# A change to a kernel

A Trainium2 kernel in raw Bass. Each change is traced through the code before it is run; then its result is given, and at the end why.

## The inputs

From the reference program:

~~~python
D_MODEL = 2048
BATCH = 1
SEQ = 256
DEPTH = 1
POOL_WIDTH = D_MODEL // 2
POOL_WINDOWS = (2, 4, 8, 16)
N_POOL_GROUPS = len(POOL_WINDOWS)
POOL_GROUP = POOL_WIDTH // N_POOL_GROUPS
N_Q_HEADS = 16
N_KV_HEADS = 4
GROUP = N_Q_HEADS // N_KV_HEADS
HEAD_DIM = D_MODEL // N_Q_HEADS
NSA_WIDTH = N_Q_HEADS * HEAD_DIM
KV_WIDTH = N_KV_HEADS * HEAD_DIM
CMP_BLOCK = 32
CMP_STRIDE = 16
CMP_HIDDEN = 2 * HEAD_DIM
SEL_BLOCK = 64
N_SEL = 16
WINDOW = 512
Q_BLOCK = 128
ROPE_THETA = 10000.0
EPS = 1e-6
NEG = -1e30
FORCE = 1e6
N_BRANCHES = 2
IN_SPLITS = (POOL_WIDTH, POOL_WIDTH, NSA_WIDTH, KV_WIDTH, KV_WIDTH, KV_WIDTH, KV_WIDTH,
             KV_WIDTH, KV_WIDTH, NSA_WIDTH, 3 * N_Q_HEADS)
D_IN = sum(IN_SPLITS)
HEAD_DIM_2 = 128
N_HEADS_A = D_MODEL // 256
N_KV_A = max(1, N_HEADS_A // 4)
N_HEADS_B = D_MODEL // 256
GRID_W = 64
NA_ROWS = 8
NA_COLS = 16
ROPE_AXIS_DIM = HEAD_DIM_2 // 2
D_FF = -(-(8 * D_MODEL) // (3 * 256)) * 256
NORM_EPS = 1e-6
def setup_inputs(seed=0):
    out = dict(first_inputs(seed))
    for name, value in second_inputs(seed + 1).items():
        if name != "x":
            out[name + "_2"] = value
    return out
def setup_inputs(seed=0):
    import zlib
    import numpy as np
    out = dict(_drawn_inputs(seed))
    spreads = {}
    factors = {'cmp_pe_k': 8.0,
     'cmp_w1_k': 3.286,
     'cmp_w2_k': 3.148,
     'cmp_pe_v': 7.384,
     'b_merge': 8.0,
     'b_ada_2': 3.214,
     'norm1_w_2': 8.0,
     'q_norm_w_2': 8.0,
     'k_norm_w_2': 8.0,
     'nat_rpb_2': 8.0,
     'norm2_w_2': 3.652}
    for name, (base, spread) in spreads.items():
        noise = np.random.default_rng([zlib.crc32(name.encode()), seed]).standard_normal(out[name].shape)
        drawn = base * np.exp(spread * noise) if base else spread * noise
        out[name] = __import__('jax').numpy.asarray(drawn.astype(out[name].dtype))
    for name, factor in factors.items():
        out[name] = (out[name] * factor).astype(out[name].dtype)
    return out
~~~

## The kernel

This version passes the check below. Parts that the changes do not touch are left out, as marked.

~~~python
from contextlib import ExitStack, contextmanager
import numpy as np
import concourse.bass as bass
from concourse import mybir
ALU = mybir.AluOpType
ACT = mybir.ActivationFunctionType
AX = mybir.AxisListType
F32 = mybir.dt.float32
F32R = mybir.dt.float32r
P = 128
S = 256
TB = S // P
D = 2048
KT = D // P
NC = 512
TW = 1024
RING = 4
ADA_RING = 3
N_CONSTS = 9
EPS = 1e-6
NEG = -1e30
HD = 128
HALF = HD // 2
SCALE = HD ** -0.5
POOL_W = 1024
WINDOWS = (2, 4, 8, 16)
POOL_G = POOL_W // len(WINDOWS)
NQ, NKV = 16, 4
CMP_BLOCK, CMP_STRIDE = 32, 16
N_CMP = (S - CMP_BLOCK) // CMP_STRIDE + 1
CMP_ROWS = NKV * N_CMP
CMP_H = 2 * HD
# ... lines 33 to 43 left out
T_Q = T_K // 4
# ... lines 45 to 76 left out
class At:
    def __init__(self, base, per=0, i=None):
        self.base, self.per, self.i = base, per, i
    def __add__(self, k):
        return At(self.base + k, self.per, self.i)
    @property
    def n(self):
        return self.base if self.i is None else self.per * self.i + self.base
    def slot(self, ring):
        assert self.per % ring == 0
        return self.base % ring
    def lap(self, ring, scale):
        c = (self.base // ring + 1) * scale
        return c if self.i is None else (self.per // ring * scale) * self.i + c
# ... lines 91 to 105 left out
def build(nc, t):
    ctx = ExitStack()
    with ctx:
# ... lines 109 to 121 left out
        raw = at("raw", 0, [P, RING, TW])
        w_hi = at("w_hi", 16 * K, [P, RING, TW], F32R)
        w_lo = at("w_lo", 32 * K, [P, RING, TW], F32R)
# ... lines 125 to 153 left out
        sums = const("sums", [P, TB, 2, 4])
# ... lines 155 to 165 left out
        ADA = 89 * K
# ... lines 167 to 169 left out
        g12 = at("g12", ADA, [P, 2, 4, NC])
        R = ADA + 20 * K
        SC = R + 72 * K
# ... lines 173 to 180 left out
        x1 = at("x1", R + 40 * K, [P, 4, TB, NC])
# ... lines 182 to 193 left out
        acc = at("acc", R + 8 * K, [P, 4, TB, NC])
# ... lines 195 to 212 left out
        squares = at("squares", SC + 16 * K, [P, 2, NC])
# ... lines 214 to 249 left out
        ps = ctx.enter_context(nc.psum_tensor("ps", [P, 8, NC], F32))
        def pair(g):
            k = g.slot(2)
            return ps[:, 2 * k:2 * k + 2, :]
        raw_landed = [sem(f"raw_landed{k}") for k in range(RING)]
        hi_done, lo_done, tile_used = sem("hi_done"), sem("lo_done"), sem("tile_used")
# ... lines 256 to 262 left out
        first_in, zeros_in, x0_in, raw0_in = sem("first_in"), sem("zeros_in"), sem("x0_in"), sem("raw0_in")
        half0_hi, half0_lo = sem("half0_hi"), sem("half0_lo")
# ... lines 265 to 267 left out
        t_hi = sem("t_hi")
        proj_in = sem("proj_in")
        dve_chain, act_chain = sem("dve_chain"), sem("act_chain")
# ... lines 271 to 284 left out
        block_done, x_sum, xw_ready, sq_done = sem("block_done"), sem("x_sum"), sem("xw_ready"), sem("sq_done")
# ... lines 286 to 329 left out
        TH, n = {}, 0
# ... lines 331 to 335 left out
        SUM0, SQ0 = {"norm2": 0, "norm3": 5, "tail": 10}, {"norm2": 8, "norm3": 24, "tail": 32}
# ... lines 337 to 377 left out
        def _(pool):
# ... lines 379 to 495 left out
            pool.wait_ge(tile_used, T0["out2"])
            pool.dma_start(scale2_b[:], row(4)).then_inc(scale_rows, 16)
            pool.wait_ge(tile_used, T0["out2"] + T_K)
            pool.dma_start(shift2_b[:], row(3)).then_inc(shift_rows, 16)
            pool.wait_ge(tile_used, T0["ff_first"])
# ... lines 501 to 503 left out
            pool.wait_ge(tile_used, T0["ff_first"] + 2 * T_K)
# ... lines 505 to 511 left out
            pool.dma_start(g12[:, 1], row(5)).then_inc(g_in, 16)
        @block.scalar
        def _(act):
            chain = Count(act_chain)
            def link(ins):
                chain.on(ins)
                act.wait_ge(act_chain, chain.n)
            def split(k):
                act.wait_ge(raw_landed[k.slot(RING)], k.lap(RING, 16))
                if not (k.i is None and k.base < RING):
                    act.wait_ge(tile_used, (k + (1 - RING)).n)
                if k.i is None and k.base == T0["gbr"]:
                    act.wait_ge(kb_sum, 2)
                    act.activation(wg[:, :, 0, :], raw_gates(k), ACT.Copy).then_inc(hi_done, 1)
                    return
                act.activation(w_hi[:, k.slot(RING), :], raw[:, k.slot(RING), :], ACT.Copy).then_inc(hi_done, 1)
# ... lines 528 to 531 left out
            def split_aside(name, k, n):
                act.wait_ge(raw_landed[k.slot(RING)], k.lap(RING, 16))
                act.activation(extra[name][n][0][:], raw[:, k.slot(RING), :], ACT.Copy).then_inc(hi_done, 1)
            def split_after(k, used):
                act.wait_ge(raw_landed[k.slot(RING)], k.lap(RING, 16))
                act.wait_ge(tile_used, used)
                act.activation(w_hi[:, k.slot(RING), :], raw[:, k.slot(RING), :], ACT.Copy).then_inc(hi_done, 1)
            def t_copy(r, dst, src=None):
                act.wait_ge(t_done, (r + 1).n)
                act.activation(dst, ps[:, 4 + r.slot(2), :] if src is None else src, ACT.Copy).then_inc(t_free, 1)
            squared = [0]
            def square(c, tb, x):
                n = squared[0]
                if n >= 2:
                    act.wait_ge(sq_done, n - 1)
                squared[0] += 1
                act.activation(squares[:, n % 2], x[:, c, tb, :], ACT.Square,
                               accum_out=sums[:, tb, int(x is xw), c:c + 1]).then_inc(sq_done, 1)
            def chunk_squares(name, c):
                act.wait_ge(x_sum, SUM0[name] + c + 1)
# ... lines 552 to 557 left out
            def last_squares(name, tb):
                act.wait_ge(x_sum, SUM0[name] + 3 + tb + 1)
# ... lines 560 to 567 left out
            def across(name, kp):
                def round_hi(q):
                    c, tb = ROUNDS[q]
                    act.wait_ge(t_done, TG[name] + q + 1)
                    act.activation(a_hi[:, 4 * c:4 * c + 4, tb * P:(tb + 1) * P],
                                   ps[:, 4 + q % 4, :].rearrange("p (k s) -> p k s", k=4), ACT.Copy).then_inc(t_hi, 1)
# ... lines 574 to 592 left out
            def attention(a, i, g, tg, k):
# ... lines 594 to 599 left out
                def from_halves(dst, c, f):
# ... lines 601 to 603 left out
                    act.wait_ge(tile_used, (k + (c + 1) * T_K).n)
# ... lines 605 to 629 left out
                if nsa_:
# ... lines 631 to 633 left out
                    act.activation(vcg[0:PC_V], vc[:, i, :].bitcast(F32), ACT.Copy).then_inc(a.v_ready, 1)
                between = {"nsa": 2, "gqa": 0, "na": 1}[a.kind]
                fill(a.fill[0] - between)
                for h in range(2):
                    if nsa_:
                        act.wait_ge(t_done, (r + 1).n)
                        act.activation(q_hi[:, 2 * h:2 * h + 2, :], ps[:, 4 + r.slot(2), :], ACT.Copy).then_inc(qk_hi, 1)
# ... lines 641 to 659 left out
                for j in range(nu + 1):
# ... lines 661 to 672 left out
                    if j < nu:
                        w = a.keys(a.units[j][0])
                        act.wait_ge(a.max_ready, (u0 + j + 1).n)
                        for row in range(4):
                            e = act.activation(prob[:, j % 2, row, 0:w], score(row, w), ACT.Exp,
                                               bias=nms[:, row:row + 1], scale=1.0 if na_ else SCALE,
                                               accum_out=den[:, row:row + 1])
# ... lines 680 to 683 left out
                        act.sem_inc(a.exp_done, 1)
# ... lines 685 to 691 left out
                    if j:
                        tb, h0 = a.units[j - 1]
                        if nsa_:
                            act.wait_ge(a.o_ready, (u0 + j).n)
                            act.activation(y_hi[:, i, h0:h0 + 2, tb * P:(tb + 1) * P],
                                           ot[:].rearrange("p (h s) -> p h s", h=2), ACT.Copy)\
                                .then_inc(a.y_hi_done, 1)
                        else:
                            act.wait_ge(a.pv_done, (u0 + j + 1).n)
                            dst = yb_hi if na_ else ya_hi
                            act.activation(dst[:, i, :, tb * P:(tb + 1) * P],
                                           ps[:, 6, :].rearrange("p (h s) -> p h s", h=4),
                                           ACT.Copy).then_inc(a.y_hi_done, 1)
# ... lines 705 to 707 left out
                assert fill.at == a.chunks * T_K
            for a in (nsa, gqa, na):
                act.sem_inc(a.exp_done, 1)
                act.sem_inc(a.y_hi_done, 1)
                act.sem_inc(a.aux_free, 1)
            act.sem_inc(half_free, 1)
            act.sem_inc(half2_free, 1)
            x_first = t["x"].rearrange("(b p) n -> p b n", b=TB)
            act.dma_start(x0[:, 0, :, 0:S], x_first[:, :, 0:S]).then_inc(x0_in, 16)
            act.dma_start(x0[:, 0, :, S:NC], x_first[:, :, S:NC]).then_inc(x_in[0], 16)
            act.wait_ge(t_free, 2)
            act.activation(warm[:], cmx[:], ACT.Copy)
            act.wait_ge(first_in, 16)
            for r in range(8):
                if r:
                    split(At(r))
                act.wait_ge(t_done, TG["norm1"] + r + 1)
                for m in range(2):
                    k = 2 * r + m
                    hi = act.activation(a_hi[:, k, :], ps[:, 4 + r % 2, m * S:(m + 1) * S], ACT.Copy, scale=n1T[:, k:k + 1])
                hi.then_inc(t_hi, 1)
                if r == 0:
                    act.wait_ge(raw0_in, 16)
                    act.activation(w_hi[:, 0, 0:NC], raw[:, 0, 0:NC], ACT.Copy).then_inc(half0_hi, 1)
                    act.wait_ge(raw_landed[0], 16)
                    act.activation(w_hi[:, 0, NC:TW], raw[:, 0, NC:TW], ACT.Copy).then_inc(hi_done, 1)
                    act.wait_ge(x_in[0], 16)
                square(r // 2, r % 2, x0)
            split(At(8))
            split(At(9))
            act.wait_ge(norm_var, 1)
            act.activation(rstd[:, :], rstd[:, :], ACT.Sqrt).then_inc(norm_std, 1)
            split(At(10))
            split(At(11))
            act.wait_ge(rstd_ready, 1)
            def evict(c, g, f):
                act.activation(proj[:, c, 0], pair(g)[:, 0], f, scale=rstd[:, 0:1])
                act.activation(proj[:, c, 1], pair(g)[:, 1], f, scale=rstd[:, 1:2]).then_inc(acc_free, 1)
            def project(name, c, n=0):
                steps(At(T0[name] + n * T_K), T_K)
                evict(c, At(G0[name] + n), ACT.Copy)
            def hidden(n):
                k, name = At(T0[("cmp_k_vw", "cmp_v_q1")[n]]), ("cmp_k", "cmp_v")[n]
                steps(k, 2 * T_K - 2)
                act.wait_ge(tile_used, (k + (2 * T_K - 2)).n)
                act.activation(hdn[:], pair(At(G0[name]))[0:2 * CMP_ROWS, 0, 0:CMP_H], ACT.Copy).then_inc(acc_free, 1)
                act.wait_ge(acc_free, G0[name] + 1 + 2)
                act.sem_inc(hdn_ready, 1)
# ... lines 756 to 780 left out
            act.activation(kb[:, :, 0, :], kbf[:], ACT.Copy).then_inc(kb_hi_done, 1)
# ... lines 782 to 785 left out
            act.wait_ge(tile_used, T0["cmp_k_vw"] + 2 * T_K)
            act.activation(kb[:, :, 0, :], kbf[:], ACT.Copy).then_inc(kb_hi_done, 1)
            steps(At(T0["gbr"]), 1)
            act.wait_ge(tile_used, T0["gbr"] + 1)
            act.activation(gbT[:], pair(At(G0["gbr"]))[0:6 * NQ, 0, 0:S], ACT.Copy).then_inc(acc_free, 1)
# ... lines 791 to 801 left out
            act.activation(vc[:], ps[0:PC_V, 5, :].rearrange("p (h d) -> p h d", h=NKV), ACT.Copy).then_inc(vc_hi, 1)
# ... lines 803 to 811 left out
            act.sem_inc(gates_out, 16)
            with turns(act, nsa.groups, chain, len(nsa.units) + 3) as i:
                attention(nsa, i, At(0, 1, i), At(TG["nsa"], nsa.tg, i), At(T0["nsa"], 3 * T_K, i))
            def rows_copy(n, rows):
# ... lines 816 to 818 left out
                act.activation(rowsT[0:rows, :], ps[0:rows, 7, 0:P], ACT.Copy).then_inc(rows_ready, 1)
            def merged_hi(name, q):
# ... lines 821 to 823 left out
                act.activation(a_hi[:, 4 * c:4 * c + 4, tb * P:(tb + 1) * P],
                               ps[:, 4 + r % 2, :].rearrange("p (k s) -> p k s", k=4), ACT.Copy).then_inc(t_hi, 1)
            def pool_hi(r):
                act.wait_ge(t_done, TG["pool"] + r + 1)
                act.activation(yp_hi[:, 2 * r:2 * r + 2, :], ps[:, 4 + (TG["pool"] + r) % 2, :], ACT.Copy).then_inc(t_hi, 1)
            k = T0["merge1"]
            steps(At(k), 2)
            for r in range(4):
                act.wait_ge(po_done, r + 1)
                act.activation(poT[:, 2 * r:2 * r + 2, :], ps[:, 4 + r, :], ACT.Copy).then_inc(po_copied, 1)
# ... lines 834 to 897 left out
            def act_hi(j, dst):
                for r in range(2):
                    tr = At(TG["ff"] + r + 2 * j.base, 2 * j.per, j.i)
                    act.wait_ge(t_done, (tr + 1).n)
                    act.activation(dst[:, 2 * r:2 * r + 2, :], ps[:, 4 + tr.slot(2), :], ACT.Copy).then_inc(t_hi, 1)
# ... lines 903 to 917 left out
            with act.Fori(1, FC - 1) as j:
                ff_chunk(At(T0["ff"] - per, per, j), At(G0["ff"] - 6, 6, j), At(0, 1, j))
                steps(At(T0["ff"] - per + 2 * T_K, per, j), 4 * T_Q)
# ... lines 921 to 923 left out
            steps(k + 2 * T_K, T_Q)
            act_hi(At(FC - 1), f2_hi)
            steps(k + (2 * T_K + T_Q), 7 * T_Q)
            act.activation(warm[:], ident[:, 0:2], ACT.Sqrt)
            def finish(tb):
                act.wait_ge(inv_ready, tb + 1)
                for c in range(2):
                    act.wait_ge(fin_ready, c + 1)
                    act.activation(xn[:, c, tb, :], acc[:, c, tb, :], ACT.Copy, scale=inv_rms[:, tb, 0:1])\
                        .then_inc(act_out, 1)
                for c in range(2):
                    act.wait_ge(act_out, 2 * tb + c + 1)
                    act.dma_start(t["out"][tb * P:(tb + 1) * P, c * NC:(c + 1) * NC], xn[:, c, tb, :])\
                        .then_inc(out_done, 16)
            for c in range(2):
                act.wait_ge(x_sum, SUM0["tail"] + c + 1)
                for tb in range(TB):
                    square(c, tb, x1)
            for tb in range(TB):
                for c in range(2, 4):
                    act.wait_ge(x_sum, SUM0["tail"] + 2 * tb + c + 1)
                    square(c, tb, x1)
                std("tail", tb)
                finish(tb)
        @block.vector
        def _(dve):
            chain = Count(dve_chain)
            def link(ins):
                chain.on(ins)
                dve.wait_ge(dve_chain, chain.n)
            def split(k):
                dve.wait_ge(hi_done, (k + 1).n)
                if k.i is None and k.base == T0["gbr"]:
                    dve.tensor_tensor(wg[:, :, 1, :], raw_gates(k), wg[:, :, 0, :].bitcast(F32), ALU.subtract)\
                        .then_inc(lo_done, 1)
                    return
                dve.tensor_tensor(w_lo[:, k.slot(RING), :], raw[:, k.slot(RING), :],
                                  w_hi[:, k.slot(RING), :].bitcast(F32), ALU.subtract).then_inc(lo_done, 1)
            def split_aside(name, k, n):
                dve.wait_ge(hi_done, (k + 1).n)
                hi, lo = extra[name][n]
                dve.tensor_tensor(lo[:], raw[:, k.slot(RING), :], hi[:].bitcast(F32), ALU.subtract).then_inc(lo_done, 1)
            def modulation(k, m):
                dve.wait_ge(ada_landed[k.slot(ADA_RING)], k.lap(ADA_RING, 16))
                a = ada[:, k.slot(ADA_RING), :]
                half = k.base % 2
                assert k.per % 2 == 0
                dve.tensor_tensor_reduce(out=a, in0=a, in1=cb[:, half * TW:(half + 1) * TW], scale=1.0, scalar=0.0,
                                         op0=ALU.mult, op1=ALU.add, accum_out=mod_part[:, m:m + 1])\
                    .then_inc(ada_used, 1)
            def modulation2(k, m, tiles, c):
                dve.wait_ge(ada2_landed[k.slot(2)], k.lap(2, 16))
                a, half = tiles[:, k.slot(2), :], k.base % 2
                dve.tensor_tensor_reduce(out=a, in0=a, in1=c[:, half * TW:(half + 1) * TW], scale=1.0, scalar=0.0,
                                         op0=ALU.mult, op1=ALU.add, accum_out=mod_part[:, m:m + 1])\
# ... lines 979 to 991 left out
            def rope(src, dst, tmp, trig, bcast, done=None):
# ... lines 993 to 997 left out
                last = dve.tensor_tensor(dst[1], tmp[2], tmp[3], ALU.add)
# ... lines 999 to 1001 left out
                else:
                    last.then_inc(done, 1)
# ... lines 1004 to 1007 left out
            def attention(a, i, g, k, ada0=None, kept=None):
# ... lines 1009 to 1013 left out
                def merge_gate(c):
                    if nsa_ and c:
# ... lines 1016 to 1019 left out
                        dve.scalar_tensor_tensor(out=gst1[:, 0], in0=ps[:, 0, :], scalar=rstd[:, 0:1], in1=bias_c[:],
                                                 op0=ALU.mult, op1=ALU.add).then_inc(half_free, 1)
                        dve.wait_ge(tile_used, (k + (c + 1) * T_K).n)
                        dve.scalar_tensor_tensor(out=gst1[:, 1], in0=ps[:, 1, :], scalar=rstd[:, 1:2], in1=bias_c[:],
                                                 op0=ALU.mult, op1=ALU.add).then_inc(half2_free, 1)
                        dve.wait_ge(half_free, (hc + c + 2).n)
                        dve.wait_ge(half2_free, (hc + c + 2).n)
                        dve.sem_inc(gate_sum, 1)
                fill = Fill(k, lambda x: split(x + RING), merge_gate)
                if nsa_:
# ... lines 1030 to 1042 left out
                    for h in range(2):
                        dve.wait_ge(qk_hi, (parts + (h + 1)).n)
                        dve.tensor_tensor(q_lo[:, 2 * h:2 * h + 2, :],
                                          ps[:, 4 + (TG["nsa"] + h) % 2, :].rearrange("p (h s) -> p h s", h=2),
                                          q_hi[:, 2 * h:2 * h + 2, :].bitcast(F32), ALU.subtract).then_inc(t_free, 1)
                    dve.wait_ge(qk_hi, (parts + 3).n)
                    dve.tensor_tensor(k_lo[:], ps[:, 7, 0:2 * S].rearrange("p (b s) -> p b s", b=2),
                                      kT1[:].bitcast(F32), ALU.subtract).then_inc(a.aux_free, 1)
# ... lines 1051 to 1060 left out
                for j in range(nu + 1):
                    if j < nu:
# ... lines 1063 to 1083 left out
                        if na_:
                            dve.sem_inc(bias_used, 1)
# ... lines 1086 to 1115 left out
                        last = dve.tensor_tensor(pj, pj, cf[:].unsqueeze(2).to_broadcast([P, 4, w]), ALU.mult)
                        if nsa_:
                            dve.wait_ge(dve_chain, chain.n)
                            last = dve.tensor_tensor(pc[:, j % 2, :, 64:64 + N_CMP], pcp, pcj, ALU.subtract)
                        last.then_inc(a.p_ready, 1)
                        if nsa_ and j == 1:
                            modulation(ada0 + 2, 2)
                    def gated(u, tb, h0):
                        dve.wait_ge(a.pv_done, (u + 1 + 1).n)
                        dve.tensor_tensor(ot[:].rearrange("p (h s) -> p h s", h=2),
                                          ps[:, 6, 0:a.nh * P].rearrange("p (h s) -> p h s", h=a.nh),
                                          gT[:, h0:h0 + 2, tb * P:(tb + 1) * P], ALU.mult).then_inc(a.o_ready, 1)
# ... lines 1128 to 1133 left out
                    if j:
# ... lines 1135 to 1144 left out
                        dve.tensor_tensor(lo, o, hi.bitcast(F32), ALU.subtract).then_inc(a.y_done, 1)
# ... lines 1146 to 1152 left out
                    c0 = ADA0["gates2"] + ada0.base
                    dve.wait_ge(ada2_used, ada0.n + n)
                    dve.tensor_copy(mod2[:, c0:c0 + n], mod_part[:, 0:n]).then_inc(mod_kept, 1)
                    dve.wait_ge(mod_kept, kept.n + 1)
            for a in (nsa, gqa, na):
                dve.sem_inc(a.y_done, 1)
            dve.sem_inc(gate_used, 1)
            link(dve.memset(vcg[:].bitcast(F32), 0.0))
            dve.memset(squares[:, 1, 0:P], 0.0).then_inc(zeros_in, 1)
            link(dve.memset(kcT[:].bitcast(F32), 0.0))
            dve.memset(nmax[:, :], 0.0).then_inc(acc_free, 3)
            dve.memset(cmx[:, :], 0.0).then_inc(t_free, 2)
            dve.wait_ge(first_in, 16)
            for r in range(8):
                if r:
                    split(At(r))
                dve.wait_ge(t_hi, TH["norm1"] + r + 1)
                for m in range(2):
                    k = 2 * r + m
                    lo = dve.scalar_tensor_tensor(out=a_lo[:, k, :], in0=ps[:, 4 + r % 2, m * S:(m + 1) * S],
                                                  scalar=n1T[:, k:k + 1], in1=a_hi[:, k, :].bitcast(F32),
                                                  op0=ALU.mult, op1=ALU.subtract)
                lo.then_inc(t_free, 1)
                if r == 0:
                    dve.wait_ge(half0_hi, 1)
                    dve.tensor_tensor(w_lo[:, 0, 0:NC], raw[:, 0, 0:NC], w_hi[:, 0, 0:NC].bitcast(F32), ALU.subtract)\
                        .then_inc(half0_lo, 1)
                    dve.wait_ge(hi_done, 1)
                    dve.tensor_tensor(w_lo[:, 0, NC:TW], raw[:, 0, NC:TW], w_hi[:, 0, NC:TW].bitcast(F32), ALU.subtract)\
                        .then_inc(lo_done, 1)
            split(At(8))
            dve.wait_ge(sq_done, 8)
            link(dve.tensor_reduce(rstd[:], sums[:, :, 0, :], AX.X, ALU.add))
            dve.tensor_scalar(rstd[:, :], rstd[:, :], 1.0 / D, EPS, ALU.mult, ALU.add).then_inc(norm_var, 1)
            split(At(9))
            dve.wait_ge(norm_std, 1)
            link(dve.reciprocal(rstd[:, :], rstd[:, :]))
            dve.sem_inc(rstd_ready, 1)
            split(At(10))
            split(At(11))
# ... lines 1193 to 1196 left out
            def block_sum(n, half):
                src = ckT[:, n].rearrange("p h (m l) -> p h m l", l=CMP_STRIDE)[:, :, half:half + N_CMP, :]
                ls = slice(half * CMP_STRIDE, (half + 1) * CMP_STRIDE)
                dst = kbf[:, ls, :].rearrange("p l (h m) -> p h m l", h=NKV)
                for h in range(NKV):
                    chain.on(dve.tensor_tensor(dst[:, h], src[:, h],
                                               peT[:, n, ls].unsqueeze(1).to_broadcast([P, N_CMP, CMP_STRIDE]), ALU.add))
                if half:
                    dve.wait_ge(dve_chain, chain.n)
                    dve.sem_inc(kb_sum, 1)
            def block_lo(n):
                dve.wait_ge(kb_hi_done, n + 1)
                dve.tensor_tensor(kb[:, :, 1, :], kbf[:], kb[:, :, 0, :].bitcast(F32), ALU.subtract).then_inc(kb_ready, 1)
# ... lines 1210 to 1242 left out
            dve.sem_inc(kc_roped, 1)
            dve.wait_ge(vc_hi, 1)
            dve.tensor_tensor(vc[32:64], ps[32:64, 5, :].rearrange("p (h d) -> p h d", h=NKV), vc[32:64].bitcast(F32),
                              ALU.subtract).then_inc(cmp_ready, 1)
# ... lines 1247 to 1251 left out
            dve.tensor_tensor(kcT[:, :, 1, 0:N_CMP], ps[:, 7, 0:CMP_ROWS].rearrange("p (h n) -> p h n", h=NKV),
                              kcT[:, :, 0, 0:N_CMP].bitcast(F32), ALU.subtract).then_inc(cmp_ready, 1)
# ... lines 1254 to 1266 left out
            dve.sem_inc(mod_ready, 1)
            def merged_lo(name, q):
                c, tb = MERGED[q]
                r = TG[name] + q
                cols = slice(tb * P, (tb + 1) * P)
                dve.wait_ge(t_hi, TH[name] + q + 1)
                dve.tensor_tensor(a_lo[:, 4 * c:4 * c + 4, cols], ps[:, 4 + r % 2, :].rearrange("p (k s) -> p k s", k=4),
                                  a_hi[:, 4 * c:4 * c + 4, cols].bitcast(F32), ALU.subtract).then_inc(t_free, 1)
            def pool_lo(r):
                dve.wait_ge(t_hi, TH["pool"] + r + 1)
                dve.tensor_tensor(yp_lo[:, 2 * r:2 * r + 2, :], ps[:, 4 + (TG["pool"] + r) % 2, :],
                                  yp_hi[:, 2 * r:2 * r + 2, :].bitcast(F32), ALU.subtract).then_inc(t_free, 1)
            def gate_part(blk, c, k, n, g, gate):
                dve.wait_ge(gates_back, 32 * c + 32 * (4 * blk + 1))
                dve.wait_ge(tile_used, k + n)
                dve.tensor_tensor(gate[:], pair(At(g)), gate[:], ALU.mult).then_inc(acc_free, 1)
            def merged_sum(c, g):
                dve.wait_ge(acc_free, g + 4)
                link(dve.tensor_tensor(ya[:, c], ga[:], gb[:], ALU.add))
                dve.sem_inc(gate_used, 1)
                dve.sem_inc(merged_ready, 1)
            for c in range(4):
                k, g = T0["merge1"] + c * (T_K + T_H), G0["merge1"] + 2 * c
                if c == 0:
# ... lines 1291 to 1293 left out
                    for h in range(2):
                        gp = proj[:, 12 + h]
                        chain.on(dve.tensor_tensor(gp, gp, both(scale_b[:, h]), ALU.mult))
                    steps(At(k + 2), 2)
                    dve.wait_ge(dve_chain, chain.n)
                    for h in range(2):
                        dve.wait_ge(z_done, h + 1)
                        gp = proj[:, 12 + h]
                        dve.tensor_tensor(gp, ps[:, 4 + 2 * h:6 + 2 * h, :], gp, ALU.mult).then_inc(y_pool_ready, 1)
# ... lines 1303 to 1317 left out
                gate_part(0, c, k, T_K + T_H, g + 1, ga)
                merged_sum(c, g)
            dve.wait_ge(x1_in, 32)
            def variance(name, tb):
                v = inv_rms[:, tb, :]
                if name == "norm2":
                    dve.wait_ge(sq_done, SQ0[name] + 12 + 2 * (tb + 1))
                    link(dve.tensor_reduce(v, sums[:, tb], AX.X, ALU.add))
                    link(dve.tensor_scalar(v, v, 1.0 / D, None, ALU.mult))
                    link(dve.tensor_scalar(v[:, 0:1], v[:, 0:1], EPS, None, ALU.add))
                    dve.scalar_tensor_tensor(out=v[:, 1:2], in0=v[:, 0:1], scalar=EPS, in1=v[:, 1:2],
                                             op0=ALU.mult, op1=ALU.add).then_inc(var_ready, 1)
                else:
                    dve.wait_ge(sq_done, SQ0[name] + 6 + tb + 1 if name == "norm3" else SQ0[name] + 6 + 2 * tb)
                    v = v[:, 0:1]
                    link(dve.tensor_reduce(v, sums[:, tb, 0], AX.X, ALU.add))
                    dve.tensor_scalar(v, v, 1.0 / D, EPS, ALU.mult, ALU.add).then_inc(var_ready, 1)
            def inverse(name, tb):
                dve.wait_ge(std_ready, VAR0[name] + tb + 1)
                v = inv_rms[:, tb, 0:2 if name == "norm2" else 1]
                link(dve.reciprocal(v, v))
            def across(name, kc, g, kp, add, spread, spare=lambda n: None):
                shift, which = (shift1_b, 1) if name == "norm2" else (shift2_b, 0)
                def normed(q):
                    c, tb = ROUNDS[q]
                    x = xn[:, c, tb, :]
                    dve.scalar_tensor_tensor(out=x, in0=x, scalar=inv_rms[:, tb, which:which + 1], in1=shift[:, c],
                                             op0=ALU.mult, op1=ALU.add).then_inc(xn_ready, 1)
                def round_lo(q):
                    c, tb = ROUNDS[q]
                    cols = slice(tb * P, (tb + 1) * P)
                    dve.wait_ge(t_hi, TH[name] + q + 1)
                    dve.tensor_tensor(a_lo[:, 4 * c:4 * c + 4, cols], ps[:, 4 + q % 4, :].rearrange("p (k s) -> p k s", k=4),
                                      a_hi[:, 4 * c:4 * c + 4, cols].bitcast(F32), ALU.subtract).then_inc(t_free, 1)
                dve.wait_ge(block_done, BLOCK0[name] + 1)
                add(0)
# ... lines 1354 to 1360 left out
                dve.wait_ge(tile_used, kc + T_K)
                add(1)
# ... lines 1363 to 1388 left out
            def out1_sum(c, tb, g):
                w = slice(0, TB) if tb is None else slice(tb, tb + 1)
                x = x1[:, c, w]
                ins = dve.tensor_tensor(x, pair(g)[:, w], x, ALU.add)
# ... lines 1393 to 1397 left out
                dve.sem_inc(x_sum, 1)
                link(dve.tensor_tensor(xw[:, c, w], x, fin1_b[:, c].unsqueeze(1).to_broadcast([P, w.stop - w.start, NC]),
                                       ALU.mult))
                dve.sem_inc(xw_ready, 1)
            for c in range(4):
# ... lines 1403 to 1426 left out
                if c < 3:
# ... lines 1428 to 1430 left out
                    dve.wait_ge(tile_used, k + T_K)
# ... lines 1432 to 1436 left out
            def copy_out(c, k, g):
                dve.wait_ge(tile_used, (k + T_K).n)
# ... lines 1439 to 1465 left out
            dve.tensor_scalar(hss[:], hss[:], 1.0 / HD, EPS, ALU.mult, ALU.add).then_inc(hss_ready, 1)
# ... lines 1467 to 1480 left out
            dve.sem_inc(gqa.q_ready, 2)
            dve.wait_ge(acc_free, G0["pad2"] + 2)
            dve.sem_inc(proj_in, 1)
# ... lines 1484 to 1489 left out
            dve.sem_inc(mod_ready, 1)
# ... lines 1491 to 1506 left out
            def out2_sum(c, tb, g):
# ... lines 1508 to 1510 left out
                ins = dve.tensor_tensor(scaled, pair(g)[:, w], g12[:, 0, c, :].unsqueeze(1).to_broadcast([P, n, NC]), ALU.mult)
# ... lines 1512 to 1517 left out
                dve.sem_inc(x_sum, 1)
            def spread2(c):
                link(dve.tensor_tensor(xn[:, c], x1[:, c], both(scale2_b[:, c]), ALU.mult))
            for c in range(4):
# ... lines 1522 to 1543 left out
                if c < 3:
                    steps(At(k + RING), T_K - RING if c < 2 else WHOLE)
                    dve.wait_ge(tile_used, k + T_K)
# ... lines 1547 to 1552 left out
            def act_lo(j, hi, lo):
                for r in range(2):
                    tr = At(TG["ff"] + r + 2 * j.base, 2 * j.per, j.i)
                    h = At(TH["ff"] + r + 2 * j.base, 2 * j.per, j.i)
                    dve.wait_ge(t_hi, (h + 1).n)
                    dve.tensor_tensor(lo[:, 2 * r:2 * r + 2, :], ps[:, 4 + tr.slot(2), :],
                                      hi[:, 2 * r:2 * r + 2, :].bitcast(F32), ALU.subtract).then_inc(t_free, 1)
            def gated(k, g):
                dve.wait_ge(acc_free, (g + 3).n)
                dve.wait_ge(tile_used, (k + 2 * T_K).n)
                dve.tensor_tensor(f_act[:], pair(g + 1), f_silu[:], ALU.mult).then_inc(acc_free, 1)
                dve.wait_ge(acc_free, (g + 4).n)
                dve.sem_inc(act_ready, 1)
# ... lines 1566 to 1570 left out
            def down(k, g, c0, c1, a=None):
                for c in range(c0, c1):
# ... lines 1573 to 1575 left out
                    dve.wait_ge(tile_used, (k + (c + 1) * T_Q).n)
                    dve.tensor_tensor(acc[:, c], pair(g + c), acc[:, c], ALU.add).then_inc(acc_free, 1)
# ... lines 1578 to 1592 left out
            dve.sem_inc(mod_ready, 1)
# ... lines 1594 to 1613 left out
            steps(At(k), T_Q)
            act_lo(At(FC - 1), f2_hi, f2_lo)
            steps(At(k + T_Q), T_Q)
            dve.wait_ge(fin_in, 32)
            for c in range(2):
                n = k + (3 + c) * T_Q
                steps(At(n - T_Q), 1)
                dve.wait_ge(tile_used, n)
                dve.tensor_tensor(acc[:, c], pair(At(g + c)), g2(c), ALU.mult).then_inc(acc_free, 1)
                steps(At(n - T_Q + 1), 1)
                dve.wait_ge(acc_free, g + c + 3)
                link(dve.tensor_tensor(x1[:, c], x1[:, c], acc[:, c], ALU.add))
                dve.sem_inc(x_sum, 1)
            steps(At(k + 4 * T_Q), T_Q)
            dve.tensor_tensor(acc[:, 0], x1[:, 0], both(final_b[:, 0]), ALU.mult).then_inc(fin_ready, 1)
            steps(At(k + 5 * T_Q), T_Q)
            dve.tensor_tensor(acc[:, 1], x1[:, 1], both(final_b[:, 1]), ALU.mult).then_inc(fin_ready, 1)
            def last_sum(tb, c):
                if tb:
                    dve.wait_ge(tile_used, k + (4 + c + 1) * T_Q)
                else:
                    dve.wait_ge(block_done, BLOCK0["tail"] + c - 1)
                link(dve.tensor_tensor(acc[:, c, tb], pair(At(g + c))[:, tb], g12[:, 1, c, :], ALU.mult))
                link(dve.tensor_tensor(x1[:, c, tb], x1[:, c, tb], acc[:, c, tb], ALU.add))
                dve.sem_inc(x_sum, 1)
            def finish(tb, c):
                dve.scalar_tensor_tensor(out=xn[:, c, tb, :], in0=x1[:, c, tb, :], scalar=inv_rms[:, tb, 0:1],
                                         in1=final_b[:, c], op0=ALU.mult, op1=ALU.mult).then_inc(out_ready, 1)
            last_sum(0, 2)
            last_sum(0, 3)
            variance("tail", 0)
            inverse("tail", 0)
            dve.sem_inc(inv_ready, 1)
            last_sum(1, 2)
            finish(0, 2)
            last_sum(1, 3)
            finish(0, 3)
            variance("tail", 1)
            inverse("tail", 1)
            dve.sem_inc(inv_ready, 1)
            finish(1, 2)
            finish(1, 3)
        @block.tensor
        def _(pe):
            def tile(k, out, n, of, hi, lo, kts=2, rows=P, blocks=TB, width=NC):
                pe.wait_ge(lo_done, (k + 1).n)
                s = k.slot(RING)
                for q in range(kts):
                    cols = slice(q * width, (q + 1) * width)
                    m = n * kts + q
                    for tb in range(blocks):
                        o = out[0:rows, tb, 0:width]
                        pe.matmul(o, hi(m, tb), w_hi[:, s, cols], start=m == 0, stop=False)
                        pe.matmul(o, hi(m, tb), w_lo[:, s, cols], start=False, stop=False)
                        mm = pe.matmul(o, lo(m, tb), w_hi[:, s, cols], start=False, stop=m == of * kts - 1)
                mm.then_inc(tile_used, 1)
            def half_tile(k, out, n, of, hi, lo, tb, w=None):
                if tb == 0:
                    pe.wait_ge(lo_done, (k + 1).n)
                s = k.slot(RING)
                whi, wlo = w or (w_hi[:, s, :], w_lo[:, s, :])
                for q in range(2):
                    cols = slice(q * NC, (q + 1) * NC)
                    m = 2 * n + q
                    o = out[:, tb, :]
                    pe.matmul(o, hi(m, tb), whi[:, cols], start=m == 0, stop=False)
                    pe.matmul(o, hi(m, tb), wlo[:, cols], start=False, stop=False)
                    mm = pe.matmul(o, lo(m, tb), whi[:, cols], start=False, stop=m == of * 2 - 1)
                return mm
# ... lines 1683 to 1698 left out
            ah, al = part(a_hi), part(a_lo)
            def across(name, kc, gc, ko):
# ... lines 1701 to 1713 left out
                for j in range(WHOLE, T_K):
                    mm = half_tile(kc + j, pair(gc), j, T_K, ah, al, 0, dealt[j])
                mm.then_inc(block_done, 1)
                for j in [HELD] + ASIDE:
                    half_tile(kc + j, pair(gc), j, T_K, ah, al, 1, dealt[j]).then_inc(tile_used, 1)
# ... lines 1719 to 1727 left out
                for j in range(RING):
                    if j % 2 == 0:
                        round_in(2 + j // 2)
                    half_tile(ko + j, pair(go), j, T_K, ah, al, 1).then_inc(tile_used, 1)
# ... lines 1732 to 1741 left out
            def attention(a, i, g, tg, k):
# ... lines 1743 to 1748 left out
                def gate_tile(x):
                    c, n = fill.at // T_K, fill.at % T_K
                    s = x.slot(RING)
                    pe.wait_ge(lo_done, (x + 1).n)
                    for tb in range(TB):
# ... lines 1754 to 1759 left out
                        for q in range(2):
                            cols = slice(q * NC, (q + 1) * NC)
# ... lines 1762 to 1765 left out
                            mm = pe.matmul(o, lo, w_hi[:, s, cols], start=False, stop=m == KT - 1)
                        if tb == 1:
                            mm.then_inc(tile_used, 1)
                        elif n == T_K - 1:
                            mm.then_inc(half_done, 1)
# ... lines 1771 to 1808 left out
                for j in range(nu + 1):
                    if j < nu:
# ... lines 1811 to 1813 left out
                        for n, h in enumerate(range(h0, h0 + a.nh)):
                            if nsa_:
# ... lines 1816 to 1823 left out
                                mm = pe.matmul(small[:, 0:CMP_STRIDE], q2, kcT[:, i, 0, :], start=False, stop=True,
                                               skip_group_check=True)
                            else:
                                lhs = qT[:, h, tb * P:(tb + 1) * P]
                                mm = pe.matmul(score(n, S), lhs, kT[:, h if na_ else 0, :], start=True, stop=True)
                        mm.then_inc(a.qk_done, 1)
# ... lines 1830 to 1851 left out
                    if j:
# ... lines 1853 to 1858 left out
                        for n in range(len(rounds)):
                            pe.wait_ge(t_free, (r + (n + 3)).n)
                            last = n == len(rounds) - 1
                            if na_:
                                sb = rounds[n][0][1]
                                for h in range(4):
                                    v = proj[:, 7 + i, sb, h * HD:(h + 1) * HD]
                                    mm = pe.matmul(ps[:, 6, h * P:(h + 1) * P], v, pt[:, n % 2, h * P:(h + 1) * P],
                                                   start=n == 0 and h == 0, stop=last, skip_group_check=True)
                            else:
                                for m, (b, sb) in enumerate(rounds[n]):
                                    v = vg[:, sb, b, :] if nsa_ else proj[:, 2, sb, 256 + i * HD:256 + (i + 1) * HD]
                                    cols = slice(m * a.nh * P, (m + 1) * a.nh * P)
                                    mm = pe.matmul(ps[:, 6, 0:a.nh * P], v, pt[:, n % 2, cols],
                                                   start=n == 0 and not nsa_, stop=last and m == len(rounds[n]) - 1)
                        mm.then_inc(a.pv_done, 1)
                        r = r + len(rounds)
                assert fill.at == a.chunks * T_K
            for a in (nsa, gqa, na):
                pe.sem_inc(a.pv_done, 1)
            pe.wait_ge(zeros_in, 1)
            def idle_turns(n):
                for _ in range(n):
                    pe.matmul(ps[:, 7, 0:P], squares[:, 1, 0:P], squares[:, 1, 0:P], start=True, stop=True)
            idle_turns(11)
            pe.wait_ge(first_in, 16)
            def x_turn(r):
                if r == 0:
                    pe.wait_ge(x0_in, 16)
                elif r == 1 or r % 2 == 0:
                    pe.wait_ge(x_in[r // 2], 16)
                turn(At(TG["norm1"] + r), [x0[:, r // 2, tb, (2 * (r % 2) + m) * P:(2 * (r % 2) + m + 1) * P]
                                           for m in range(2) for tb in range(TB)]).then_inc(t_done, 1)
            k, g = At(T0["kcvc"]), At(G0["kcvc"])
            pe.wait_ge(acc_free, (g + 1).n)
            x_turn(0)
            idle_turns(7)
            pe.wait_ge(t_free, TG["norm1"] + 3)
            for q in range(2):
                if q:
                    pe.wait_ge(lo_done, 1)
                else:
                    pe.wait_ge(half0_lo, 1)
                cols = slice(q * NC, (q + 1) * NC)
                for tb in range(TB):
                    out = pair(g)[:, tb, :]
                    pe.matmul(out, ah(q, tb), w_hi[:, 0, cols], start=q == 0, stop=False)
                    pe.matmul(out, ah(q, tb), w_lo[:, 0, cols], start=False, stop=False)
                    mm = pe.matmul(out, al(q, tb), w_hi[:, 0, cols], start=False, stop=False)
                if q == 0:
                    x_turn(1)
            mm.then_inc(tile_used, 1)
            x_turn(2)
            for j in range(1, T_K):
                pe.wait_ge(t_free, TG["norm1"] + j + 3)
                tile(k + j, pair(g), j, T_K, ah, al)
                if j + 2 < T_K:
                    x_turn(j + 2)
            def project(name, n=0):
                gemm(At(T0[name] + n * T_K), At(G0[name] + n), ah, al, T_K)
            def hidden_tile(k, out, j):
                pe.wait_ge(lo_done, (k + 1).n)
                s = k.slot(RING)
                for q in range(4):
                    m = 4 * j + q
                    cols = slice(q * CMP_H, (q + 1) * CMP_H)
                    pe.matmul(out, kb[:, m], w_hi[:, s, cols], start=m == 0, stop=False)
                    mm = pe.matmul(out, kb[:, m], w_lo[:, s, cols], start=False, stop=m == CMP_BLOCK - 1)
                mm.then_inc(tile_used, 1)
            def hidden_beside(phase, n, g):
                pe.wait_ge(kb_ready, n + 1)
                pe.wait_ge(acc_free, g + 1)
                for k, (of_kb, j) in enumerate(BESIDE):
                    if of_kb:
                        hidden_tile(At(T0[phase] + k), pair(At(g))[0:2 * CMP_ROWS, 0, 0:CMP_H], j)
                    else:
                        if j == 0:
                            pe.wait_ge(acc_free, g + 2)
                        tile(At(T0[phase] + k), pair(At(g + 1)), j, T_K, ah, al)
# ... lines 1938 to 1958 left out
            pe.wait_ge(lo_done, T0["gbr"] + 1)
            gate_rows = pair(At(G0["gbr"]))[0:6 * NQ, 0, 0:S]
            for m in range(KT):
                pe.matmul(gate_rows, wg[:, m], a_hi[:, m, :], start=m == 0, stop=False)
                mm = pe.matmul(gate_rows, wg[:, m], a_lo[:, m, :], start=False, stop=m == KT - 1)
            mm.then_inc(tile_used, 1)
# ... lines 1965 to 1978 left out
            for n in range(2):
                for h in range(NKV):
                    for f in range(2):
                        rows, hidden = ((N_CMP, hdnT[:, f, h * N_CMP:(h + 1) * N_CMP]), (PC_V, hdnV[:, f, h, :]))[n]
                        mm = pe.matmul(ps[0:rows, 6 - n, h * HD:(h + 1) * HD], hidden, w2[:, n, f, :],
                                       start=f == 0, stop=f == 1)
                mm.then_inc(cmp_done, 1)
# ... lines 1986 to 2013 left out
            pe.sem_inc(acc_free, 1)
# ... lines 2015 to 2021 left out
            for ct in range(8):
                for tb in range(TB):
                    s0, s1 = tb * P, min(S, (tb + 1) * P + max(WINDOWS))
                    mm = pe.matmul(ps[:, 4 + ct // 2, (ct % 2) * S + s0:(ct % 2) * S + s1],
                                   proj[:, 10 + ct // 4, tb, (ct % 4) * P:(ct % 4 + 1) * P],
                                   band[:, ct // 2, tb, s0:s1], start=tb == 0, stop=tb == 1, skip_group_check=True)
                if ct % 2:
                    mm.then_inc(po_done, 1)
            for j in range(2, 4):
                tile(k + j, pair(g), j, T_K, yh, yl)
            for p in range(4):
                if p % 2 == 0:
                    pe.wait_ge(po_copied, p + 2)
                for tb in range(TB):
                    for kk in range(2):
                        mm = pe.matmul(ps[:, 4 + 2 * (p // 2) + tb, (p % 2) * POOL_G:(p % 2 + 1) * POOL_G],
                                       poT[:, 2 * p + kk, tb * P:(tb + 1) * P], mix[:, p, kk, :],
                                       start=kk == 0, stop=kk == 1)
                if p % 2:
                    mm.then_inc(z_done, 1)
# ... lines 2042 to 2077 left out
            pe.sem_inc(acc_free, 1)
# ... lines 2079 to 2111 left out
            def ff_chunk(k, g, j):
                pe.wait_ge(acc_free, (g + 1).n)
                for n in range(2):
                    tile(k + n, pair(g), n, T_K, ah, al)
                turn_act(j + -1)
                for n in range(2, T_K):
                    tile(k + n, pair(g), n, T_K, ah, al)
                gemm(k + T_K, g + 1, ah, al, T_K)
                act_in(j + -1)
            gemm(At(T0["ff_first"] + T_K), At(G0["ff_first"] + 1), ah, al, T_K)
# ... lines 2122 to 2129 left out
            def later_part(x):
                return lambda m, tb: x[:, m - 2 * T_Q, tb * P:(tb + 1) * P]
            first, second = (part(f_hi), part(f_lo)), (later_part(f2_hi), later_part(f2_lo))
            def down_half(n, c, m, of):
                for j in range(T_Q):
                    tile(k + (n * T_Q + j), pair(g + c), m + j, 2 * T_Q, *of)
            pe.wait_ge(acc_free, (g + 1).n)
            down_half(0, 0, 0, first)
            turn_act(At(FC - 1))
            pe.wait_ge(acc_free, (g + 2).n)
            down_half(1, 1, 0, first)
            act_in(At(FC - 1))
            down_half(2, 0, T_Q, second)
            down_half(3, 1, T_Q, second)
            for c in range(2, 4):
                pe.wait_ge(acc_free, (g + (c + 1)).n)
                down_half(2 + c, c, 0, first)
            for tb in range(TB):
                for c in range(2, 4):
                    for j in range(T_Q):
                        mm = half_tile(k + ((4 + c) * T_Q + j), pair(g + c), T_Q + j, 2 * T_Q, *second, tb)
                        if tb:
                            mm.then_inc(tile_used, 1)
                    if tb == 0:
                        mm.then_inc(block_done, 1)
def tiles(w):
    k, n = w.shape
    return w.reshape(k // 256, 2, P, n // NC, NC).transpose(3, 0, 2, 1, 4).reshape(-1, P, TW)
def columns(v):
    return np.ascontiguousarray(v.reshape(-1, P).T)
def constants():
    f = np.float32
    pos = np.arange(S, dtype=f)
    inv = f(10000.0) ** (-np.arange(HALF, dtype=f) / f(HALF))
    def by_token(cos_sin):
        return np.ascontiguousarray(np.stack(cos_sin).reshape(2, TB, P, HALF).transpose(2, 0, 1, 3)).astype(f)
    ang = pos[:, None] * inv[None]
    inv2 = f(10000.0) ** (-np.arange(0, HALF, 2, dtype=f) / f(HALF))
# ... lines 2168 to 2185 left out
def layout(v):
# ... lines 2187 to 2205 left out
    last = np.concatenate([d[c:c + 2 * T_Q] for c in (0, 2 * T_Q) for d in down[-2:]])
# ... lines 2207 to 2242 left out
def kernel(**inputs):
# ... lines 2244 to 2248 left out
    t["rows"] = nc.dram_tensor("rows", [6, D], F32).ap()
# ... lines 2250 to 2254 left out
~~~

## The check

Each version is built for the chip and then run in the instruction-level simulator with its race detector on. The run must end, and the outputs must be finite and agree with the reference within bounds. A version can fail by a data race, a semaphore race, a deadlock, NaN or inf, wrong values, a read of memory that it has not written, or a refusal by the build. The simulator fills memory that was never written with NaN and refuses most reads of bytes that still belong to an earlier tile.

## Change 1, to the kernel above

~~~diff
--- before.py
+++ after.py
@@ -13,6 +13,7 @@
 D = 2048
 KT = D // P
 NC = 512
+NH = NC // 2
 TW = 1024
 RING = 4
 ADA_RING = 3
@@ -942,7 +943,16 @@
             for tb in range(TB):
                 for c in range(2, 4):
                     act.wait_ge(x_sum, SUM0["tail"] + 2 * tb + c + 1)
-                    square(c, tb, x1)
+                    if tb and c == 3:
+                        for half in range(2):
+                            act.wait_ge(x_sum, SUM0["tail"] + 6 + half)
+                            act.wait_ge(sq_done, squared[0] - 1)
+                            n = squared[0]
+                            squared[0] += 1
+                            act.activation(squares[:, n % 2, 0:NH], x1[:, 3, 1, half * NH:(half + 1) * NH], ACT.Square,
+                                           accum_out=sums[:, 1, half, 3 * (1 - half):3 * (1 - half) + 1]).then_inc(sq_done, 1)
+                    else:
+                        square(c, tb, x1)
                 std("tail", tb)
                 finish(tb)
         @block.vector
@@ -1328,9 +1338,11 @@
                     dve.scalar_tensor_tensor(out=v[:, 1:2], in0=v[:, 0:1], scalar=EPS, in1=v[:, 1:2],
                                              op0=ALU.mult, op1=ALU.add).then_inc(var_ready, 1)
                 else:
-                    dve.wait_ge(sq_done, SQ0[name] + 6 + tb + 1 if name == "norm3" else SQ0[name] + 6 + 2 * tb)
+                    last = name == "tail" and tb == 1
+                    dve.wait_ge(sq_done, SQ0[name] + 6 + tb + 1 if name == "norm3" else SQ0[name] + 6 + 3 * tb)
                     v = v[:, 0:1]
-                    link(dve.tensor_reduce(v, sums[:, tb, 0], AX.X, ALU.add))
+                    squares_of = sums[:, tb].rearrange("p a c -> p (a c)")[:, 0:5 if last else 4]
+                    link(dve.tensor_reduce(v, squares_of, AX.X, ALU.add))
                     dve.tensor_scalar(v, v, 1.0 / D, EPS, ALU.mult, ALU.add).then_inc(var_ready, 1)
             def inverse(name, tb):
                 dve.wait_ge(std_ready, VAR0[name] + tb + 1)
@@ -1646,7 +1658,12 @@
             dve.sem_inc(inv_ready, 1)
             last_sum(1, 2)
             finish(0, 2)
-            last_sum(1, 3)
+            for half in range(2):
+                cols = slice(half * NH, (half + 1) * NH)
+                dve.wait_ge(tile_used, k + 8 * T_Q + half)
+                link(dve.tensor_tensor(acc[:, 3, 1, cols], pair(At(g + 3))[:, 1, cols], g12[:, 1, 3, cols], ALU.mult))
+                link(dve.tensor_tensor(x1[:, 3, 1, cols], x1[:, 3, 1, cols], acc[:, 3, 1, cols], ALU.add))
+                dve.sem_inc(x_sum, 1)
             finish(0, 3)
             variance("tail", 1)
             inverse("tail", 1)
@@ -2147,11 +2164,25 @@
             for tb in range(TB):
                 for c in range(2, 4):
                     for j in range(T_Q):
+                        if tb and c == 3 and j == T_Q - 1:
+                            break
                         mm = half_tile(k + ((4 + c) * T_Q + j), pair(g + c), T_Q + j, 2 * T_Q, *second, tb)
                         if tb:
                             mm.then_inc(tile_used, 1)
                     if tb == 0:
                         mm.then_inc(block_done, 1)
+            of, lof = second
+            last = k + (8 * T_Q - 1)
+            slot = last.slot(RING)
+            for half in range(2):
+                o = pair(g + 3)[:, 1, half * NH:(half + 1) * NH]
+                for q in range(2):
+                    m = 2 * (2 * T_Q - 1) + q
+                    cols = slice(q * NC + half * NH, q * NC + (half + 1) * NH)
+                    pe.matmul(o, of(m, 1), w_hi[:, slot, cols], start=False, stop=False)
+                    pe.matmul(o, of(m, 1), w_lo[:, slot, cols], start=False, stop=False)
+                    mm = pe.matmul(o, lof(m, 1), w_hi[:, slot, cols], start=False, stop=half * q == 1)
+                mm.then_inc(tile_used, 1)
 def tiles(w):
     k, n = w.shape
     return w.reshape(k // 256, 2, P, n // NC, NC).transpose(3, 0, 2, 1, 4).reshape(-1, P, TW)
~~~

### Trace

1. The hunks, in order.
 - Constant: `NH = NC // 2` = 256.
 - ACT, tail: the square of chunk 3, block 1 becomes two half squares. It touches `squares`, `x1`, `sums[:, 1, 0, 3]`, `sums[:, 1, 1, 0]`, `sq_done` and `x_sum`.
 - DVE, `variance`: the tail's wait becomes `6 + 3 * tb`, and the reduce reads 4 or 5 flat columns of `sums`.
 - DVE, tail: `last_sum(1, 3)` becomes two column halves of `acc`, `x1`, `g12` and `pair(g + 3)[:, 1]`, waiting on `tile_used` at `k + 8 * T_Q + half`.
 - PE, tail: the last half tile is cut out of the loop by `break` and issued as two column halves, each incrementing `tile_used`.

2. Sizes. `POOL_G` is 256, and D = 2048 gives eight tiles of 256 rows per chunk, so `T_K` = 8 and `T_Q = T_K // 4` = 2. In the PE tail `down_half` covers c = 0 and 1 with four calls of two tiles, then c = 2 and 3 first parts with two calls. That is 12 tiles, k to k+11. The loop over tb and c then covers tiles k+12 to k+15, with `tile_used` incremented only for tb = 1.

3. Do the new PE indices name the right tile? `last = k + (8 * T_Q - 1)` = k+15, and the old expression for c = 3, j = 1 is `(4 + 3) * 2 + 1` = 15. `m = 2 * 3 + q` = 6, 7; `later_part` subtracts 2·T_Q = 4 and reads rows 2, 3, as the old `2 * n + q` with n = 3 did. Columns are q·512 + half·256 for 256 columns, inside a 1024-wide slot. `k` is an At here, since `down_half` passes `k + ...` to `tile`, which takes `.n`. The weights are resident because the tb = 0 pass already waited on `lo_done` for tile k+15, and its ring slot is not refilled later in the printed tail. The indices are right.

4. Does the accumulation stay whole? Group c = 3, tb = 1 was started by `down_half(5, 3, 0, first)` with `start=m == 0`. The new six matmuls per half all have start=False, so nothing clears the written bits of the bank, and each column gets its q = 0 and q = 1 terms once. `stop=half * q == 1` is true only for half 1, q 1. The Trainium skill says the last flag has no observable effect on hardware and that hardware allows a synchronised partial read, so on hardware the values on these columns would be complete after each half.

5. Counts on `tile_used`. Before the split part, tb = 1 gives increments for k+12, k+13 and k+14, so the count stands at k+15. Half 0 raises it to k+16 = `k + 8 * T_Q`, half 1 to k+17. DVE waits k+16, then k+17. `last_sum(1, 2)` waits `k + (4 + 2 + 1) * 2` = k+14, reached after k+13. No count is missing, so nothing hangs here.

6. Counts on `x_sum`. The tail adds 1 for c = 0, 1 for c = 1, then (0,2), (0,3), (1,2): five. The halves give 6 and 7. ACT waits SUM0 + 5 for c = 2 of block 1, then `+ 6 + half` = 6, 7. These agree.

7. Counts on `sq_done`. The tail starts at 32: four squares for c = 0, 1, two for block 0, one for c = 2 of block 1, two halves: 41. `variance` waits 32 + 6 for tb = 0 and 32 + 9 for tb = 1. The half squares use n = 39 and 40. Before n = 39 the wait is 38, which covers index 37, the last user of slot 1; before n = 40 it is 39, which covers index 38, the last user of slot 0. Both closed.

8. Are the five statistics written before the reduce? Half 0 writes `sums[:, 1, 0, 3:4]`, half 1 `sums[:, 1, 1, 0:1]`. Flattened by a·4 + c these are columns 3 and 4; columns 0 to 2 come from chunks 0, 1, 2. The slice 0:5 reads exactly these. For norm3 and tail block 0 the slice is 0:4, the same columns as `sums[:, tb, 0]`. The old norm2 value in column 4 of block 1 is overwritten, not added to, by a fresh accumulator output, and the wait for 41 covers it.

9. Neighbours on DVE. Each half's product and sum is wrapped in `link`, which waits for completion before `x_sum` rises. `finish(0, 3)` reads chunk 3 of block 0, which the halves do not write. `finish(1, 3)` comes after `variance` and `inverse`. The `acc` bytes for c = 3 are not touched by ACT's `finish`, which reads c = 0 and 1. Nothing open there.

10. Which PSUM bank do the two engines use between the two increments? `pair(g + 3)[:, 1]` is `ps[:, 2 * k + 1, :]`, one bank of 512 fp32 values. Both halves lie in it: bytes 0 to 1023 and 1024 to 2047. After half 0's `mm.then_inc(tile_used, 1)`, PE goes on at once to six matmuls onto columns 256:512 of that bank, with no wait between.

11. What holds the DVE read of half 0 away from them? The line is `dve.wait_ge(tile_used, k + 8 * T_Q + half)`, met with half = 0 as soon as half 0 completes. Then `pair(At(g + 3))[:, 1, cols]` reads columns 0:256 of the bank on all 128 partitions. The second half's matmuls are not waited for until half = 1, which DVE reaches only after its half 0 product and sum. PE waits on nothing DVE does. So a TensorE write and a VectorE read of the same bank and all four quadrants are unordered.

12. Do disjoint columns excuse it? The Trainium skill's page on PSUM says no: any two engines on one bank and quadrant at once raise a collision, also at disjoint columns, and the rule is to guard by bank rather than by address. In time they overlap: six 256-column matmuls take about 109 ns each warm, some 650 ns in all, against a read that starts after a semaphore wait. By contrast, the unchanged `last_sum(0, c)` reads `[:, 0]` while PE writes `[:, 1]`, which is the other bank of the pair.

13. Weighing. Counts, indices and statistics all close, and on hardware the accumulation does too. What remains is the half 0 read in DVE against the half 1 matmuls in PE, in one bank with nothing ordering them, on every schedule. The forecast is a reported PSUM bank conflict, before any value is compared.

Verdict before the run: it fails with a data race (chance of passing: 8 in 100).

### Result

The version failed with a data race.

~~~text
PsumBankConflict: PSUM bank conflict (core 0): DVE READ(ps) and the earlier PE WRITE(ps) both use PSUM bank 1, partitions 0-31, and nothing orders them: the earlier instruction is PE instruction #10175 and engine DVE is only synchronized with PE instructions through #10169.
Prior Instruction I-12802 :  PE Matmult out=[dt.float32@ps_set+768:[[4096, 128], [1, 256]]] in=[dt.float32r@w_hi_50_set+768:[[4096, 128], [1, 256]], dt.float32r@f2_lo_115_set+896:[[1024, 128], [1, 128]]] start_tensor_calc=False stop_tensor_calc=True tile_size=(128, 128) tile_position=(0, 0)  update:S[tile_used]++1
Current Instruction I-5835 : DVE TensorTensor wait:S[tile_used]>=769 out=[dt.float32@acc_110_set+3584:[[4096, 128], [1, 256]]] in=[dt.float32@ps_set+512:[[4096, 128], [1, 256]], dt.float32@g12_88_set+3584:[[4096, 128], [1, 256]]] op=AluOpType.mult  update:S[dve_chain]++1
~~~

## Trying a fix

Steps 10 to 12 found it: `wait:S[tile_used]>=769` is half 0's count, reaching PE #10169, while #10175 ends half 1 at `ps_set+768`, also bank 1. Halves need separate banks: close bank 1 one tile early, accumulate the last tile in banks 4 and 5.

~~~diff
--- before.py
+++ after.py
@@ -1659,8 +1659,11 @@
             last_sum(1, 2)
             finish(0, 2)
+            dve.wait_ge(tile_used, k + 8 * T_Q - 1)
+            link(dve.tensor_tensor(acc[:, 3, 1], pair(At(g + 3))[:, 1], g12[:, 1, 3, :], ALU.mult))
+            link(dve.tensor_tensor(x1[:, 3, 1], x1[:, 3, 1], acc[:, 3, 1], ALU.add))
             for half in range(2):
                 cols = slice(half * NH, (half + 1) * NH)
                 dve.wait_ge(tile_used, k + 8 * T_Q + half)
-                link(dve.tensor_tensor(acc[:, 3, 1, cols], pair(At(g + 3))[:, 1, cols], g12[:, 1, 3, cols], ALU.mult))
+                link(dve.tensor_tensor(acc[:, 3, 1, cols], ps[:, 4 + half, cols], g12[:, 1, 3, cols], ALU.mult))
                 link(dve.tensor_tensor(x1[:, 3, 1, cols], x1[:, 3, 1, cols], acc[:, 3, 1, cols], ALU.add))
                 dve.sem_inc(x_sum, 1)
@@ -2167,5 +2170,5 @@
                         if tb and c == 3 and j == T_Q - 1:
                             break
-                        mm = half_tile(k + ((4 + c) * T_Q + j), pair(g + c), T_Q + j, 2 * T_Q, *second, tb)
+                        mm = half_tile(k + ((4 + c) * T_Q + j), pair(g + c), T_Q + j, 2 * T_Q - tb * (c // 3), *second, tb)
                         if tb:
                             mm.then_inc(tile_used, 1)
@@ -2176,11 +2179,11 @@
             slot = last.slot(RING)
             for half in range(2):
-                o = pair(g + 3)[:, 1, half * NH:(half + 1) * NH]
+                o = ps[:, 4 + half, half * NH:(half + 1) * NH]
                 for q in range(2):
                     m = 2 * (2 * T_Q - 1) + q
                     cols = slice(q * NC + half * NH, q * NC + (half + 1) * NH)
-                    pe.matmul(o, of(m, 1), w_hi[:, slot, cols], start=False, stop=False)
+                    pe.matmul(o, of(m, 1), w_hi[:, slot, cols], start=q == 0, stop=False)
                     pe.matmul(o, of(m, 1), w_lo[:, slot, cols], start=False, stop=False)
-                    mm = pe.matmul(o, lof(m, 1), w_hi[:, slot, cols], start=False, stop=half * q == 1)
+                    mm = pe.matmul(o, lof(m, 1), w_hi[:, slot, cols], start=False, stop=q == 1)
                 mm.then_inc(tile_used, 1)
 def tiles(w):
~~~

PE leaves bank 1 at count k+15, before DVE reads it; each half then has its own bank and count. No semaphore total changes. Banks 4 and 5 were last read by `act_hi` and `act_lo`, whose results `f2_hi` and `f2_lo` PE consumes first. The sum is split over two additions to `x1`, a small rounding change. The remaining risk is an unprinted use of those banks. Chance of passing: 90 in 100.

The patched version passed the check.

The pass bears out the separate banks: the patch cures the fault and keeps both the column halves and the PE/DVE overlap, adding two full-width DVE operations. It was not run on a chip. "No semaphore total changes" is false: the two new `link` calls raise `dve_chain` by two. That banks 4 and 5 were "last read" by `act_hi` and `act_lo` rests partly on left-out lines. No hunk was tested alone.

## Why change 1 failed

The deciding rule is in the Trainium skill's PSUM page: guard by bank × quadrant, not by address. Before the change, `last_sum(1, 3)` waited for the count that came from the last matmul into that bank, so no PE write followed. On a chip (not run) the failing version would be exposed: where such a pair overlaps in time, trn2 raises `PSUM_COLLISION`, the run ends with status 1004, and the read mostly returns wrong data.

The trace in hindsight. The forecast was right. Steps 10 and 11 decided it, and step 12 rightly refused disjoint columns as an excuse.

Recounted: the waits at k+16 and k+17, `x_sum` 6 and 7, 41 squares and tile k+15 in slot 0 (768 modulo 4) agree with the code or the message. The message also bears out T_Q = 2, which step 2 derived although the line defining T_K is left out. The 650 ns in step 12 is an estimate from bf16 timing, not measured for float32r.

The failing run stopped at the conflict and so left the statistics of steps 7 and 8 untested. The patched version keeps those lines, and its outputs agreed with the reference. Step 4's accumulation of the last tile within the old bank was not tested to the end, because the patched version ends that group one tile earlier and starts fresh groups in banks 4 and 5.

To carry over. When a matmul output is split by columns so that another engine can start on the first part, check whether the parts share a PSUM bank and quadrant. If so, the reader must wait for the last matmul into that bank and quadrant, not for its own columns, or, where each part is an accumulation group of its own that ends before the next part starts, the later matmuls must wait until the read has finished, or the parts need separate banks.
